# A change to a kernel

A Trainium2 kernel in Tile for eight cores. Each change is traced through the code before it is run; then its result is given, and at the end why.

## The reference

~~~python
import jax, jax.numpy as jnp
from jax import lax
import numpy as np
D_MODEL = 1024
BATCH = 1
SEQ = 1024
DEPTH = 1
HEAD_DIM = 64
RET_HEADS = 8
DSA_HEADS = 8
RET_WIDTH = RET_HEADS * HEAD_DIM
DSA_WIDTH = DSA_HEADS * HEAD_DIM
MIX_WIDTH = RET_WIDTH + DSA_WIDTH
IDX_HEADS = 8
IDX_DIM = 64
TOPK_MAX = 256
RET_CHUNK = 128
Q_BLOCK = 128
D_FF = 2816
CONV_WIDTH = 3
ROPE_THETA = 10000.0
EPS = 1e-6
IN_SIZES = (RET_WIDTH, RET_WIDTH, RET_WIDTH, RET_WIDTH,
            DSA_WIDTH, HEAD_DIM, HEAD_DIM,
            IDX_HEADS * IDX_DIM, IDX_DIM, IDX_HEADS)
IN_WIDTH = 4 * RET_WIDTH + DSA_WIDTH + 2 * HEAD_DIM + IDX_HEADS * IDX_DIM + IDX_DIM + IDX_HEADS
kernel_name = "hymba_retention_dsa_convglu_sandwich"
def rms_norm(x, g):
    xf = x.astype(jnp.float32)
    y = xf * lax.rsqrt(jnp.mean(xf * xf, axis=-1, keepdims=True) + EPS)
    return (y * g.astype(jnp.float32)).astype(x.dtype)
def rope_tables(seq_len, dim):
    inv = ROPE_THETA ** (-jnp.arange(0, dim, 2, dtype=jnp.float32) / dim)
    ang = jnp.arange(seq_len, dtype=jnp.float32)[:, None] * inv[None, :]
    return jnp.cos(ang), jnp.sin(ang)
def apply_rope(x, cos, sin):
    shape = (cos.shape[0],) + (1,) * (x.ndim - 3) + (cos.shape[1],)
    c = cos.reshape(shape)
    s = sin.reshape(shape)
    xf = x.astype(jnp.float32)
    x1, x2 = jnp.split(xf, 2, axis=-1)
    return jnp.concatenate([x1 * c - x2 * s, x2 * c + x1 * s], axis=-1).astype(x.dtype)
def split_columns(p):
    pts, acc = [], 0
    for n in IN_SIZES[:-1]:
        acc += n
        pts.append(acc)
    return jnp.split(p, pts, axis=-1)
def retention(q, k, v, gate):
    B, S, H, d = q.shape
    C = RET_CHUNK
    N = S // C
    f32 = jnp.float32
    log_g = jnp.log(1.0 - 2.0 ** (-5.0 - jnp.arange(H, dtype=f32)))
    qf = q.astype(f32).reshape(B, N, C, H, d)
    kf = (k.astype(f32) * d ** -0.5).reshape(B, N, C, H, d)
    vf = v.astype(f32).reshape(B, N, C, H, d)
    pos = jnp.arange(C, dtype=f32)
    diff = pos[:, None] - pos[None, :]
    decay_in = jnp.where(diff >= 0, jnp.exp(log_g[:, None, None] * jnp.maximum(diff, 0.0)), 0.0)
    scores = jnp.einsum('bnchd,bnmhd->bnhcm', qf, kf) * decay_in[None, None]
    inner = jnp.einsum('bnhcm,bnmhd->bnchd', scores, vf)
    zeta = jnp.exp(log_g[:, None] * (C - 1.0 - pos)[None, :])
    chunk_state = jnp.einsum('bnmhk,hm,bnmhv->bnhkv', kf, zeta, vf)
    chunk_decay = jnp.exp(log_g * C)[None, :, None, None]
    def step(R, s):
        return chunk_decay * R + s, R
    _, prev = lax.scan(step, jnp.zeros((B, H, d, d), f32), jnp.moveaxis(chunk_state, 1, 0))
    prev = jnp.moveaxis(prev, 0, 1)
    xi = jnp.exp(log_g[:, None] * (pos + 1.0)[None, :])
    cross = jnp.einsum('bnchk,bnhkv,hc->bnchv', qf, prev, xi)
    o = (inner + cross).reshape(B, S, H, d)
    o = o * lax.rsqrt(jnp.mean(o * o, axis=-1, keepdims=True) + EPS)
    o = o * jax.nn.silu(gate.astype(f32).reshape(B, S, H, d))
    return o.reshape(B, S, H * d).astype(q.dtype)
def dsa_attention(q, k, v, qi, ki, wi):
    B, S, H, d = q.shape
    k_sel = min(TOPK_MAX, S // 4)
    NB = S // Q_BLOCK
    wi = wi * (IDX_HEADS ** -0.5 * IDX_DIM ** -0.5)
    def to_blocks(a):
        return jnp.moveaxis(a.reshape((B, NB, Q_BLOCK) + a.shape[2:]), 1, 0)
    key_pos = jnp.arange(S, dtype=jnp.int32)
    def block_fn(args):
        qb, qib, wib, blk = args
        t = blk * Q_BLOCK + jnp.arange(Q_BLOCK, dtype=jnp.int32)
        rel = jax.nn.relu(jnp.einsum('bthe,bse->bths', qib, ki))
        iscore = jnp.einsum('bths,bth->bts', rel, wib).astype(jnp.float32)
        causal = key_pos[None, :] <= t[:, None]
        iscore = jnp.where(causal[None], iscore, -jnp.inf)
        _, sel = lax.top_k(iscore, k_sel)
        valid = sel <= t[None, :, None]
        k_g = jax.vmap(lambda kb, ib: kb[ib])(k, sel)
        v_g = jax.vmap(lambda vb, ib: vb[ib])(v, sel)
        logits = jnp.einsum('bthd,btkd->bhtk', qb, k_g).astype(jnp.float32) * d ** -0.5
        logits = jnp.where(valid[:, None], logits, -1e30)
        p = jax.nn.softmax(logits, axis=-1).astype(v.dtype)
        return jnp.einsum('bhtk,btkd->bthd', p, v_g)
    out = lax.map(block_fn, (to_blocks(q), to_blocks(qi), to_blocks(wi),
                             jnp.arange(NB, dtype=jnp.int32)))
    return jnp.moveaxis(out, 0, 1).reshape(B, S, H * d)
def causal_dwconv(h, w, b):
    S = h.shape[1]
    hp = jnp.pad(h, ((0, 0), (CONV_WIDTH - 1, 0), (0, 0)))
    y = b
    for j in range(CONV_WIDTH):
        y = y + hp[:, j:j + S] * w[j]
    return y
def setup_float32(seed: int = 0) -> dict:
    key = jax.random.key(0)
    ks = jax.random.split(key, 11)
    f32 = jnp.float32
    nrm = lambda k, shape, scale: jax.random.normal(k, shape, f32) * scale
    gain = lambda k: 1.0 + 0.02 * jax.random.normal(k, (DEPTH, D_MODEL), f32)
    return {
        "x": jax.random.normal(ks[0], (BATCH, SEQ, D_MODEL), f32),
        "mix_norm_pre": gain(ks[1]),
        "mix_norm_post": gain(ks[2]),
        "w_in": nrm(ks[3], (DEPTH, D_MODEL, IN_WIDTH), D_MODEL ** -0.5),
        "w_out": nrm(ks[4], (DEPTH, MIX_WIDTH, D_MODEL), MIX_WIDTH ** -0.5),
        "ffn_norm_pre": gain(ks[5]),
        "ffn_norm_post": gain(ks[6]),
        "w_up": nrm(ks[7], (DEPTH, D_MODEL, 2 * D_FF), D_MODEL ** -0.5),
        "conv_w": nrm(ks[8], (DEPTH, CONV_WIDTH, 2 * D_FF), CONV_WIDTH ** -0.5),
        "conv_b": nrm(ks[9], (DEPTH, 2 * D_FF), 0.01),
        "w_down": nrm(ks[10], (DEPTH, D_FF, D_MODEL), D_FF ** -0.5),
    }
def reference_float32(x, mix_norm_pre, mix_norm_post, w_in, w_out, ffn_norm_pre, ffn_norm_post,
              w_up, conv_w, conv_b, w_down):
    B, S, _ = x.shape
    cos_h, sin_h = rope_tables(S, HEAD_DIM)
    cos_i, sin_i = rope_tables(S, IDX_DIM)
    h = x
    for l in range(DEPTH):
        hn = rms_norm(h, mix_norm_pre[l])
        proj = hn @ w_in[l]
        rq, rk, rv, rg, aq, ak, av, iq, ik, iw = split_columns(proj)
        rq = apply_rope(rq.reshape(B, S, RET_HEADS, HEAD_DIM), cos_h, sin_h)
        rk = apply_rope(rk.reshape(B, S, RET_HEADS, HEAD_DIM), cos_h, sin_h)
        rv = rv.reshape(B, S, RET_HEADS, HEAD_DIM)
        ret_out = retention(rq, rk, rv, rg)
        aq = apply_rope(aq.reshape(B, S, DSA_HEADS, HEAD_DIM), cos_h, sin_h)
        ak = apply_rope(ak, cos_h, sin_h)
        iq = apply_rope(iq.reshape(B, S, IDX_HEADS, IDX_DIM), cos_i, sin_i)
        ik = apply_rope(ik, cos_i, sin_i)
        att_out = dsa_attention(aq, ak, av, iq, ik, iw)
        mixed = jnp.concatenate([ret_out, att_out], axis=-1) @ w_out[l]
        h = h + rms_norm(mixed, mix_norm_post[l])
        hn = rms_norm(h, ffn_norm_pre[l])
        up = causal_dwconv(hn @ w_up[l], conv_w[l], conv_b[l])
        g, u = jnp.split(up, 2, axis=-1)
        ffn = (jax.nn.silu(g) * u) @ w_down[l]
        h = h + rms_norm(ffn, ffn_norm_post[l])
    return h
_drawn_inputs = setup_float32
def setup_float32(seed=0):
    import zlib
    import numpy as np
    out = dict(_drawn_inputs(seed))
    spreads = {}
    factors = {'mix_norm_post': 3.387, 'ffn_norm_pre': 3.242, 'ffn_norm_post': 4.76, 'conv_b': 6.842}
    for name, (base, spread) in spreads.items():
        noise = np.random.default_rng([zlib.crc32(name.encode()), seed]).standard_normal(out[name].shape)
        drawn = base * np.exp(spread * noise) if base else spread * noise
        out[name] = __import__('jax').numpy.asarray(drawn.astype(out[name].dtype))
    for name, factor in factors.items():
        out[name] = (out[name] * factor).astype(out[name].dtype)
    return out
def setup_inputs():
    return {k: jnp.asarray(v).astype(jnp.bfloat16) for k, v in setup_float32(0).items()}
def reference(**inputs):
    out = reference_float32(**{k: v.astype(jnp.float32) for k, v in inputs.items()})
    return jax.tree.map(lambda v: v.astype(jnp.bfloat16), out)
~~~

## The kernel

This version passes the check below. Parts that the changes do not touch are left out, as marked.

~~~python
import contextlib
import numpy as np
import ml_dtypes
import concourse.bass as bass
from concourse import mybir
from concourse.replica_groups import PhysicalAddress, get_dma_mask_from_physical, logical_to_physical_core_id
BF = mybir.dt.bfloat16
F16 = mybir.dt.float16
F32 = mybir.dt.float32
ALU = mybir.AluOpType
# ... lines 11 to 21 stand in the diff
    inv = np.float32(10000.0) ** (-np.arange(0, 64, 2, dtype=np.float32) / np.float32(64))
    ang = np.arange(1024, dtype=np.float32)[:, None] * inv[None]
    lg = np.log(1.0 - 2.0 ** (-5.0 - np.arange(8, dtype=np.float64)))
    loc = np.arange(128, dtype=np.float64)
    rows = np.zeros((1024, C_END), np.float32)
    rows[:, C_COS:C_COS + 32] = np.cos(ang)
    rows[:, C_SIN:C_SIN + 32] = np.sin(ang)
    for n in range(8):
        sl = slice(n * 128, (n + 1) * 128)
        rows[sl, C_XI:C_XI + 8] = np.exp(lg[None] * (loc[:, None] + 1.0))
        rows[sl, C_KAP:C_KAP + 8] = np.exp(-lg[None] * (loc[:, None] + 1.0)) * 64 ** -0.5
        rows[sl, C_BASE] = 128.0 * n
# ... lines 34 to 40 stand in the diff
            for pr in range(4):
                for half in range(2):
# ... lines 43 to 54 stand in the diff
    phys = logical_to_physical_core_id(first, arm.node_id_4)
    return PhysicalAddress.from_phys(phys, node_id=arm.node_id_4)
def eight(src, dst):
    mask, n = get_dma_mask_from_physical(src, dst), 0
    for b in range(16):
        if mask >> b & 1:
            n += 1
# ... lines 62 to 64 left out
def kernel(tc, ins, outs):
    nc = tc.nc
    out = outs[0]
    PE, V, A, G, S = nc.tensor, nc.vector, nc.scalar, nc.gpsimd, nc.sync
    tab_d = nc.inline_tensor(_tables(), name="rowtab")
    idh_d = nc.inline_tensor(np.eye(128, dtype=np.float16), name="identh")
    idb_d = nc.inline_tensor(np.eye(128).astype(ml_dtypes.bfloat16), name="identb")
    def after(inst, earlier, cls=mybir.DependencyClass.Sync):
        tc.add_manual_dep(inst.ins, earlier.ins.name,
                          mybir.DependencyInfo(cls, mybir.DependencyReason.DATA), reason="bulk loads in turn")
    bulk_q = []
    def bulk(o, i, behind=None):
        d = S.dma_start(out=o, in_=i)
        if len(bulk_q) >= 3:
            after(d, bulk_q[-3])
        if behind is not None:
# ... lines 81 to 87 stand in the diff
        at_cm = tc.tile_pool(name="at", bufs=1)
        at = at_cm.__enter__()
        ps_cm = tc.tile_pool(name="ps", bufs=1, space=PSUM)
        ps = ps_cm.__enter__()
        order_cm = tc.manual_schedule(engines=ORD)
        order_cm.__enter__()
        def big():
            return ps.tile([128, 1024], F32, name="big", tag="big", bufs=2)
        def sm(dt=F32):
            return ps.tile([128, 512] if dt == F32 else [128, 1024], dt, name="sm", tag="sm", bufs=4)
        A.preload_act_table_set("natural_log_exp_and_others")
# ... lines 99 to 104 stand in the diff
        A.dma_start(out=idh[:], in_=idh_d[:, :])
        tab = cst.tile([128, C_END], F32, name="tab")
        S.dma_start(out=tab[:], in_=tab_d[bass.ds(pid * 128, 128), :])
        w_in = ins["w_in"][0].rearrange("(k p) c -> p k c", p=128)
        wi = wk.tile([128, 8, 3272], BF, name="wi", tag="wbig")
        bulk(wi[:, :, 3200:3272], w_in[:, :, 3200:3272])
        bulk(wi[:, :, 2560:2688], w_in[:, :, 2560:2688])
# ... lines 112 to 117 left out
        fz = at.tile([128, 512], BF, name="fz")
        V.memset(fz[:], 0.0)
        iot = at.tile([128, 1024], F32, name="iot", tag="t4", bufs=4)
        G.iota(iot[:], [[1, 1024]], base=0, channel_multiplier=-1, allow_small_or_imprecise_dtypes=True)
        def warm(n, lhs, rhs):
            f = sm()
            for _ in range(n):
                PE.matmul(f[:], lhs, rhs, start=True, stop=True)
        def rstd(ss, n, k, name):
            t = wk.tile([128, k], F32, name=name + "a")
            A.activation(t[:], ss, ACT.Ln, scale=1.0 / n, bias=eps6[:, 0:1])
            r = wk.tile([128, k], F32, name=name + "r")
            last = A.activation(r[:], t[:], ACT.Exp, scale=-0.5)
            return r, last
        def t4(src, k0):
            p = sm(F16)
            for k in range(4):
                PE.transpose(p[:, k * 128:(k + 1) * 128], src[:, (k0 + k) * 128:(k0 + k + 1) * 128], idh[:])
            return p[:, 0:512].rearrange("p (k r) -> p k r", k=4)
        warm(11, fz[:, 0:128], fz[:])
        junk = at.tile([128, 1024], BF, name="junk")
        ss0 = at.tile([128, 1], F32, name="ss0")
        A.activation(junk[:], xb[:], ACT.Square, accum_out=ss0[:])
# ... lines 141 to 145 left out
        for c in range(2):
            V.tensor_scalar(xs[:, c * 512:(c + 1) * 512], xg[:, c * 512:(c + 1) * 512], r0[:], None, ALU.mult)
        for c in range(2):
            V.tensor_copy(hT[:, 4 * c:4 * c + 4, :], t4(xs, 4 * c))
        warm(3, fz[:, 0:128], fz[:])
        def proj(dst, c0, n):
            for k in range(8):
                PE.matmul(dst, hT[:, k, :], wi[:, k, c0:c0 + n], start=(k == 0), stop=(k == 7))
        cosb = tab[:, C_COS:C_COS + 32]
        sinb = tab[:, C_SIN:C_SIN + 32]
        def rope_mul(E, src, H, name, tag, bufs):
            t1 = at.tile([128, 2 * H, 32], F32, name=name + "t1", tag=tag, bufs=bufs)
            t2 = at.tile([128, 2 * H, 32], F32, name=name + "t2", tag=tag, bufs=bufs)
            for t, tb in ((t1, cosb), (t2, sinb)):
                if len(src.shape) == 3:
                    E.tensor_tensor(t[:], src, tb.unsqueeze(1).to_broadcast([128, 2 * H, 32]), ALU.mult)
                else:
                    E.tensor_tensor(t[:].rearrange("p (h t) d -> p h t d", t=2), src,
                                    tb.unsqueeze(1).unsqueeze(1).to_broadcast([128, H, 2, 32]), ALU.mult)
            return t1[:].rearrange("p (h t) d -> p h t d", t=2), t2[:].rearrange("p (h t) d -> p h t d", t=2)
        def rope_add(E, dst, t12):
            t1, t2 = t12
            E.tensor_tensor(dst[:, :, 0:32], t1[:, :, 0], t2[:, :, 1], ALU.subtract)
            E.tensor_tensor(dst[:, :, 32:64], t1[:, :, 1], t2[:, :, 0], ALU.add)
        def halves(p):
            return p[:, 0:512].rearrange("p (h d) -> p h d", d=32)
        def heads(p):
            return p[:, 0:512].rearrange("p (h d) -> p h d", h=8)
        pk = sm()
        proj(pk[:, 0:72], 3200, 72)
        proj(pk[:, 72:200], 2560, 128)
        pk4 = pk[:, 0:144].rearrange("p (a b) -> p a b", a=2)[:, :, 0:64].rearrange("p a (t d) -> p a t d", t=2)
        ks2 = at.tile([128, 2, 2, 64], F16, name="ks2")
        k1, k2 = rope_mul(V, pk4, 2, "kr", "t2k", 3)
        for dup in range(2):
            V.tensor_tensor(ks2[:, :, dup, 0:32], k1[:, :, 0], k2[:, :, 1], ALU.subtract)
            V.tensor_tensor(ks2[:, :, dup, 32:64], k1[:, :, 1], k2[:, :, 0], ALU.add)
# ... lines 183 to 189 stand in the diff
        payw = A.copy(pay[:, 0:256], pkt[:, 0:256])
        ev = at.tile([128, 8, 320], F16, name="ev")
        with tc.collective(replica_groups=GROUP, shared_outs=[ev[:]], sems=1) as cc:
            (recv,) = cc.sems
            inc = cc.remote_dma_broadcast_einops(ev[:], pay[:], remote_sem=recv, repeat="R p f -> S p R f")
            cc.wait_inc(recv, inc, acquire=[ev[:]])
        for i, c0 in enumerate((768, 2048, 2304, 1024, 1280, 0, 256, 1536, 1792)):
            bulk(wi[:, :, c0:c0 + 256], w_in[:, :, c0:c0 + 256], behind=payw if i == 0 else None)
        wo = cst.tile([128, 8, 1024], BF, name="wo")
        w_out = ins["w_out"][0].rearrange("(k p) c -> p k c", p=128)
        for k in range(0, 8, 2):
            bulk(wo[:, k:k + 2], w_out[:, k:k + 2])
        for i, nm in ((1, "mix_norm_post"), (2, "ffn_norm_pre"), (3, "ffn_norm_post")):
            bulk(gb[:, i], ins[nm][0:1, :].to_broadcast([128, 1024]))
        idb = cst.tile([128, 128], BF, name="idb")
        bulk(idb[:], idb_d[:, :])
# ... lines 206 to 213 left out
        wus = [None] * NCH
        def load_up(ci, pool, behind=None):
            tgu = pool.tile([128, 2, 8, 256], BF, name=f"wu{ci}", tag=f"wu{ci}")
            for gu in range(2):
                c0 = 2816 * gu + ci * 256
                bulk(tgu[:, gu], w_up[:, :, c0:c0 + 256], behind=behind)
            wus[ci] = tgu
# ... lines 221 to 226 stand in the diff
                PE.transpose(p[:, j * 128:(j + 1) * 128], src[:, 2 * j:2 * j + 2].rearrange("p a b -> p (a b)"), idh[:])
            return p[:, 0:512].rearrange("p (j r) -> p j r", j=4)
# ... lines 229 to 245 stand in the diff
        dgc = at.tile([128, 28, 128], F16, name="dgc")
# ... lines 247 to 253 stand in the diff
            p, c = units[u]
            sps = []
            for half in range(2):
                lo = 64 * half
                sp = sm()
                PE.matmul(sp[:], iqT[lo:lo + 64, p, :], ev[lo:lo + 64, 4 * c:4 * c + 4, 0:128], start=True, stop=True)
                sps.append(sp)
            ra = at.tile([128, 512], F16, name="rl", tag="rl", bufs=6)
            A.activation(ra[:], sps[0][:], ACT.Relu, scale=0.125)
            rb = at.tile([128, 512], F16, name="rl", tag="rl", bufs=6)
            V.tensor_scalar(rb[:], sps[1][:], 0.0, 0.125, ALU.max, ALU.mult)
            rls[u] = (ra, rb)
# ... lines 266 to 272 stand in the diff
            score(u)
            weigh(u - 1)
# ... lines 275 to 303 stand in the diff
        rv = at.tile([128, 8, 64], F16, name="rv")
        rg = at.tile([128, 512], F32, name="rg", tag="t2b", bufs=2)
        eg = at.tile([128, 512], F32, name="eg")
        spay = at.tile([128, 4, 64], BF, name="spay")
        sev = at.tile([128, 8, 4, 64], BF, name="sev")
        aqT = at.tile([128, 4, 128], F16, name="aqT")
        rT = at.tile([128, 2, 4, 128], F16, name="rT")
        sc0 = at.tile([128, 8, 128], F16, name="sc0")
        of = at.tile([128, 8, 64], F32, name="of", tag="t2b", bufs=2)
        st = {}
        def project(c0):
            p = sm()
            proj(p[:], c0, 512)
            return p
        def side(w):
            hs = slice(8 * w, 8 * w + 8)
            A.copy(rqk[:, hs], heads(project(512 * w)))
            rope_add(G, rqr[:, hs], rope_mul(G, rqk[:, hs].rearrange("p h (t d) -> p (h t) d", t=2), 8, f"rr{w}", "t2k", 3))
            G.tensor_tensor(rqs[:, hs], rqr[:, hs], tab[:, C_XI + 8 * w:C_XI + 8 * w + 8].unsqueeze(2).to_broadcast([128, 8, 64]), ALU.mult)
        def step_k():
            side(1)
        def step_v():
            A.copy(rv[:], heads(project(1024)))
        def step_q():
            side(0)
        def step_aq():
            A.copy(aqT[:], pe_t4(aqs))
            st["lp"] = [logits(0), logits(1)]
        def step_g():
# ... lines 333 to 341 stand in the diff
            for j in range(4):
                PE.matmul(pst[:, j * 128:(j + 1) * 128], rqs[:, 8 + 2 * j:10 + 2 * j].rearrange("p a b -> p (a b)"),
                          rv[:, 2 * j:2 * j + 2].rearrange("p a b -> p (a b)"), start=True, stop=True)
            pst3 = pst[:, 0:512].rearrange("p (j d) -> p j d", j=4)
            A.copy(spay[0:64], pst3[0:64, :, 0:64])
            A.copy(spay[64:128], pst3[64:128, :, 64:128])
            with tc.collective(replica_groups=GROUP, shared_outs=[sev[:]], sems=1) as cc:
                (recv,) = cc.sems
                inc = cc.remote_dma_broadcast_einops(sev[:].rearrange("p r j d -> p r (j d)"), spay[:].rearrange("p j d -> p (j d)"),
                                                     remote_sem=recv, repeat="R p f -> S p R f")
                cc.wait_inc(recv, inc, acquire=[sev[:]])
        def step_kT():
            A.copy(rT[:, 1], pe_t4(rqs[:, 8:16]))
        def step_qT():
            A.copy(rT[:, 0], pe_t4(rqs[:, 0:8]))
        def step_scores(half):
            scr = sm()
            lo = 64 * half
            for j in range(4):
                PE.matmul(scr[:, j * 128:(j + 1) * 128], rT[lo:lo + 64, 1, j, :], rT[lo:lo + 64, 0, j, :], start=True, stop=True)
            hs = slice(4 * half, 4 * half + 4)
            A.copy(sc0[:, hs], scr[:].rearrange("p (h c) -> p h c", h=4))
            G.tensor_tensor(sc0[:, hs], sc0[:, hs], c01[:].unsqueeze(1).to_broadcast([128, 4, 128]), ALU.mult)
        def step_prev():
            pp = sm()
            for j in range(4):
                for m in range(7):
                    PE.matmul(pp[:, j * 64:(j + 1) * 64], dgc[:, m * 4 + j, :], sev[:, m, j, :], start=(m == 0), stop=(m == 6))
            pp3 = pp[:, 0:256].rearrange("p (j d) -> p j d", j=4)
            A.copy(prev[0:64, :, 0:64], pp3[0:64])
            A.copy(prev[64:128, :, 64:128], pp3[64:128])
        def step_out():
            po = sm()
            for j in range(4):
                PE.matmul(po[:, j * 128:(j + 1) * 128], rT[:, 0, j, :], prev[:, j, :], start=True, stop=False)
                for half in range(2):
                    h = 2 * j + half
                    PE.matmul(po[:, h * 64:(h + 1) * 64], sc0[:, half * 4 + j, :], rv[:, h, :], start=False, stop=(half == 1))
            A.copy(of[:], heads(po))
            o2 = at.tile([128, 8, 64], F32, name="o2", tag="t2k", bufs=3)
            G.tensor_tensor(o2[:], of[:], of[:], ALU.mult)
            G.tensor_tensor(of[:], of[:], eg[:].rearrange("p (h d) -> p h d", h=8), ALU.mult)
            st["o2"] = o2
        def step_norm():
            oss = at.tile([128, 8], F32, name="oss")
            V.tensor_reduce(oss[:], st["o2"][:], mybir.AxisListType.X, ALU.add)
            rr, _ = rstd(oss[:], 64, 8, "rr_")
            ros = at.tile([128, 8, 64], F16, name="ros")
            G.tensor_tensor(ros[:], of[:], rr[:].unsqueeze(2).to_broadcast([128, 8, 64]), ALU.mult)
            st["ros"] = ros
# ... lines 392 to 394 left out
        ats = at.tile([128, 8, 64], F16, name="ats")
        selb = at.tile([128, 1024], BF, name="selb")
        def logits(h):
            lo = 64 * (h % 2)
            lp = big()
            for c in range(2):
                PE.matmul(lp[:, c * 512:(c + 1) * 512], aqT[lo:lo + 64, h // 2, :],
# ... lines 402 to 404 left out
        def masked(h, lp):
            lm = at.tile([128, 1024], F32, name="lm", tag="t4", bufs=4)
            V.tensor_tensor_reduce(lm[:], lp[:], selb[:], -0.125, 3e38, ALU.add, ALU.min, accum_out=mn[:, h:h + 1])
            lms[h] = lm
        def expo(h):
            pr = at.tile([128, 1024], F16, name="pr", tag="pr", bufs=2)
            A.activation(pr[:], lms[h][:], ACT.Exp, bias=mn[:, h:h + 1], scale=-1.0, accum_out=den[:, h:h + 1])
            prs[h] = pr
        def turn(h):
            pt = sm(F16)
# ... lines 415 to 421 stand in the diff
                st["pav"] = sm()
            for j in range(8):
                PE.matmul(st["pav"][:, h * 64:(h + 1) * 64], pTs[h][:, j * 128:(j + 1) * 128], ev[:, j, 256:320],
                          start=(j == 0), stop=(j == 7))
        def scale_out(c):
# ... lines 427 to 448 stand in the diff
            turn(h)
            if h + 2 < 8:
# ... lines 451 to 484 stand in the diff
        def load_dn(j0):
            bulk(wd[:, j0:j0 + 2], w_dn[:, j0:j0 + 2])
        for j0 in range(0, 14, 2):
# ... lines 488 to 514 stand in the diff
        r2, r2i = rstd(tot2, 1024, 1, "r2")
        pc = sm(BF)
        PE.transpose(pc[:, 0:88], cA[:], idb[0:88, 0:88])
        PE.transpose(pc[:, 128:216], cB[:], idb[0:88, 0:88])
        cv = cst.tile([128, 4, 44], F32, name="cv")
        A.copy(cv[:, 0:2], pc[:, 0:88].rearrange("p (a t) -> p a t", a=2))
        A.copy(cv[:, 2:4], pc[:, 128:216].rearrange("p (a t) -> p a t", a=2))
        hs = ff.tile([128, 1024], F16, name="hs")
        h2T = ff.tile([128, 8, 130], F16, name="h2T")
        hp = ff.tile([128, 8, 2], F16, name="hp")
        for c in range(2):
            V.tensor_scalar(hs[:, HALVES[c]], hg[:, HALVES[c]], r2[:], None, ALU.mult)
        for c in range(2):
            p = t4(hs, 4 * c)
# ... lines 529 to 538 stand in the diff
            if n % 2 == 1 or n == 0:
# ... lines 540 to 559 stand in the diff
            pu = pf_pool.tile([128, 512], F32, name="pu", tag="pu", bufs=6)
            res = []
            for gu in range(2):
                dst = pu[:, gu * 130:gu * 130 + 130]
                for k in range(8):
                    PE.matmul(dst, w[:, gu, k, jj * 128:(jj + 1) * 128], h2T[:, k, :], start=(k == 0), stop=(k == 7))
# ... lines 566 to 572 stand in the diff
                res.append(y)
            sg = ff.tile([128, 128], F32, name="sg", tag="sg", bufs=4)
            silu = A.activation(sg[:], res[0][:], ACT.Silu)
            hh = ff.tile([128, 128], BF, name="hh", tag="hh", bufs=7)
            G.tensor_tensor(hh[:], sg[:], res[1][:], ALU.mult)
            pend.append((j, hh))
            if len(pend) > LAG:
                d = pend.pop(0)
# ... lines 581 to 597 stand in the diff
            G.memset(oev[:], 0.0)
            oevs.append(oev)
        for i, (c0, n) in enumerate(PIECES):
            ob = ff.tile([128, n], BF, name=f"ob{i}")
            V.scalar_tensor_tensor(ob[:], t3[:, c0:c0 + n], r3[:], h1[:, c0:c0 + n], ALU.mult, ALU.add)
            obs.append(ob)
        with tc.collective(replica_groups=GROUP, shared_outs=[o[:] for o in oevs], sems=len(PIECES)) as cc:
            for arm in tc.SwitchCoreId([mybir.EngineType.Pool]):
                rank = arm.logical % 8
                if rank > 0:
                    pa = root_of(arm)
                    for i in range(len(PIECES)):
                        cc.remote_dma(oevs[i][:, rank], obs[i][:], remote_sem=cc.sems[i], pid=pa.pnc, routing_id=pa.rid,
                                      dma_engine_mask=eight(arm.pa.phys, pa.phys))
                else:
                    cc.wait_entry_barrier(synchronizes=[o[:] for o in oevs])
                    for i in range(len(PIECES)):
                        cc.wait_inc(cc.sems[i], 56, acquire=[oevs[i][:]])
        for i, (c0, n) in enumerate(PIECES):
            o = out[0].rearrange("(r p) f -> p r f", p=128)[:, :, c0:c0 + n]
            S.dma_start(out=o[:, 1:8], in_=oevs[i][:, 1:8])
            A.dma_start(out=o[:, 0], in_=obs[i][:])
~~~

## The check

Each version is built for the chip and then run in the instruction-level simulator with its race detector on. The run must end, and the outputs must be finite and agree with the reference within bounds. A version can fail by a data race, a semaphore race, a deadlock, NaN or inf, wrong values, a read of memory that it has not written, or a refusal by the build. The simulator fills memory that was never written with NaN and refuses most reads of bytes that still belong to an earlier tile. Tile gives a tile its slot at its first write; tiles of one tag take their slots in the order in which the code first writes them, while other ready work may be reordered; a deadlock over slots is found when the kernel is built.

## Change 1, to the kernel above

~~~diff
--- before.py
+++ after.py
@@ -11,11 +11,12 @@
 ACT = mybir.ActivationFunctionType
 PSUM = bass.MemoryType.PSUM
 GROUP = [list(range(8))]
-ROUNDS = 8
+ROUNDS = 7
 HALF = -512.0
 NEG = -1e30
+HIDDEN = -6e4
 C_COS, C_SIN, C_XI, C_KAP, C_BASE, C_BRK, C_CAP, C_HALO, C_COEF, C_W, C_END = (
-    0, 32, 64, 72, 80, 81, 83, 84, 92, 124, 124 + 8 * ROUNDS)
+    0, 32, 64, 72, 80, 81, 83, 84, 92, 124, 124 + 15 * ROUNDS)
 def input_shard_spec():
     return {"x": (None, ("core_a", "core_b", "hbm"), None)}
 def _tables():
@@ -34,7 +35,7 @@
         t = n * 128 + loc
         rows[sl, C_BRK] = 1.0 / np.maximum(t + 1 - 255, 1.0)
         rows[sl, C_BRK + 1] = 1.0 / 256
-        rows[sl, C_CAP] = np.where(t < 256, -1e29, 3e38)
+        rows[sl, C_CAP] = np.where(t < 256, -5.5e4, 3e38)
         if n > 0:
             rows[sl, C_HALO + n - 1] = 1.0
         for m in range(n):
@@ -43,12 +44,14 @@
                     c = np.exp(lg[2 * pr + half] * 128.0 * (n - m))
                     a = n * 128 + half * 64
                     rows[a:a + 64, C_COEF + m * 4 + pr] = c
-    for s in range(2):
-        for r in range(ROUNDS):
-            w = 3.0 ** -(r + 1)
-            c = C_W + (s * ROUNDS + r) * 4
-            rows[:, c:c + 2] = (1 - 2 * s) * w
-            rows[:, c + 2] = w * (4 / 3 if s else (-1.0 if r + 1 == ROUNDS else -2 / 3))
+    for r in range(ROUNDS):
+        w = 4.0 ** -(r + 1)
+        for s, (sign, i) in enumerate(((1, 1), (-1, 2), (1, 3))):
+            c = C_W + (s * ROUNDS + r) * 5
+            rows[:, c:c + 3] = sign * w
+            rows[:, c + 3] = -sign * w * (0.75 * i if r + 2 < ROUNDS else 0.5)
+            if r + 1 == ROUNDS:
+                rows[:, c:c + 4] = 2 * w, 0, 0, -2 * w
     return rows
 def root_of(arm):
     first = arm.logical - arm.logical % 8
@@ -81,7 +84,7 @@
             after(d, behind)
         bulk_q.append(d)
         return d
-    ORD = {mybir.EngineType.PE, mybir.EngineType.Activation, mybir.EngineType.DVE}
+    ORD = {mybir.EngineType.PE, mybir.EngineType.Activation, mybir.EngineType.DVE, mybir.EngineType.SP}
     with contextlib.ExitStack() as es:
         cst = es.enter_context(tc.tile_pool(name="cst", bufs=1))
         wk = es.enter_context(tc.tile_pool(name="wk", bufs=1))
@@ -99,6 +102,7 @@
         xb = wk.tile([128, 1024], BF, name="xb")
         S.dma_start(out=xb[:], in_=ins["x"][0])
         pid = S.partition_id()
+        pidv = V.partition_id()
         gb = cst.tile([128, 4, 1024], BF, name="gb")
         A.dma_start(out=gb[:, 0], in_=ins["mix_norm_pre"][0:1, :].to_broadcast([128, 1024]))
         idh = cst.tile([128, 128], F16, name="idh")
@@ -183,7 +187,7 @@
         pay = at.tile([128, 320], F16, name="pay")
         A.copy(pay[:, 256:320], pk[:, 136:200])
         iws = at.tile([128, 8], F32, name="iws")
-        A.mul(iws[:], pk[:, 64:72], 8 ** -0.5)
+        A.copy(iws[:], pk[:, 64:72])
         pkt = sm(F16)
         for a in range(2):
             PE.transpose(pkt[:, a * 128:(a + 1) * 128], ks2[:, a].rearrange("p a b -> p (a b)"), idh[:])
@@ -221,6 +225,11 @@
         NRES = 4
         for ci in range(NRES):
             load_up(ci, cst)
+        def pe_t2(src, j0):
+            p = sm(F16)
+            for j in range(2):
+                PE.transpose(p[:, j * 128:(j + 1) * 128], src[:, 2 * (j0 + j):2 * (j0 + j) + 2].rearrange("p a b -> p (a b)"), idh[:])
+            return p[:, 0:256].rearrange("p (j r) -> p j r", j=2)
         def pe_t4(src):
             p = sm(F16)
             for j in range(4):
@@ -229,17 +238,24 @@
         pq = sm()
         proj(pq[:, 0:512], 2688, 512)
         maskb = at.tile([128, 1024], BF, name="maskb")
-        V.tensor_scalar(maskb[:], iot[:], tab[:, C_BASE:C_BASE + 1], NEG, ALU.is_gt, ALU.mult)
+        wmx = at.tile([128, 1], F32, name="wmx")
+        V.tensor_reduce(wmx[:], iws[:], mybir.AxisListType.X, ALU.max, apply_absolute_value=True)
+        V.tensor_scalar(wmx[:], wmx[:], 128.0, 1e-20, ALU.mult, ALU.add)
+        V.reciprocal(wmx[:], wmx[:])
+        V.tensor_scalar(iws[:], iws[:], wmx[:], None, ALU.mult)
+        V.tensor_scalar(maskb[:], iot[:], tab[:, C_BASE:C_BASE + 1], HIDDEN, ALU.is_gt, ALU.mult)
         c01 = cst.tile([128, 128], F16, name="c01")
         V.tensor_scalar(c01[:], iot[:, 0:128], 0.0, None, ALU.is_ge)
         iqs = at.tile([128, 8, 64], F16, name="iqs")
-        rope_add(V, iqs, rope_mul(V, halves(pq), 8, "qr", "t2k", 3))
         iqT = at.tile([128, 4, 128], F16, name="iqT")
-        V.tensor_copy(iqT[:], pe_t4(iqs))
+        for c in range(2):
+            rope_add(V, iqs[:, 4 * c:4 * c + 4], rope_mul(V, halves(pq)[:, 8 * c:8 * c + 8], 4, f"qr{c}", "t1k", 2))
+            warm(4 - 2 * c, fz[:, 0:128], fz[:])
+            V.tensor_copy(iqT[:, 2 * c:2 * c + 2], pe_t2(iqs, 2 * c))
         dg = at.tile([128, 8, 128], F16, name="dg")
         G.tensor_tensor(dg[:], idh[:].unsqueeze(1).to_broadcast([128, 8, 128]),
                         iws[:].unsqueeze(2).to_broadcast([128, 8, 128]), ALU.mult)
-        CC = at.tile([128, ROUNDS, 4], F32, name="CC")
+        CC = at.tile([128, ROUNDS, 5], F32, name="CC")
         G.memset(CC[:], 1.0)
         prev = at.tile([128, 4, 128], F16, name="prev")
         G.memset(prev[:], 0.0)
@@ -247,7 +263,7 @@
         for c in range(4):
             G.tensor_tensor(dgc[:, 7 * c:7 * c + 7], idh[:].unsqueeze(1).to_broadcast([128, 7, 128]),
                             tab[:, C_COEF + 7 * c:C_COEF + 7 * c + 7].unsqueeze(2).to_broadcast([128, 7, 128]), ALU.mult)
-        scp = big()
+        scp = [big()[:, 0:512], big()[:, 0:512]]
         units = [(p, c) for p in range(4) for c in range(2)]
         rls = {}
         def score(u):
@@ -266,7 +282,7 @@
         def weigh(u):
             p, c = units[u]
             for half in range(2):
-                PE.matmul(scp[:, c * 512:(c + 1) * 512], dg[:, 2 * p + half, :], rls[u][half][:],
+                PE.matmul(scp[c], dg[:, 2 * p + half, :], rls[u][half][:],
                           start=(p == 0 and half == 0), stop=(p == 3 and half == 1))
         score(0)
         for u in range(1, 8):
@@ -275,29 +291,31 @@
         weigh(7)
         pa = sm()
         proj(pa[:, 0:512], 2048, 512)
-        isc = at.tile([128, 1024], F32, name="isc")
+        isc = at.tile([128, 1024], F16, name="isc")
         ssq = at.tile([128, 3], F32, name="ssq")
         for c in range(2):
             sl = slice(c * 512, (c + 1) * 512)
-            A.activation(junk[:, sl], scp[:, sl], ACT.Square, accum_out=ssq[:, c:c + 1])
-        V.tensor_tensor(isc[:, 0:512], scp[:, 0:512], maskb[:, 0:512], ALU.add)
+            A.activation(junk[:, sl], scp[c], ACT.Square, accum_out=ssq[:, c:c + 1])
+        V.tensor_tensor(isc[:, 0:512], scp[0], maskb[:, 0:512], ALU.add)
         V.tensor_tensor(ssq[:, 2:3], ssq[:, 0:1], ssq[:, 1:2], ALU.add)
-        V.tensor_tensor(isc[:, 512:1024], scp[:, 512:1024], maskb[:, 512:1024], ALU.add)
+        V.tensor_tensor(isc[:, 512:1024], scp[1], maskb[:, 512:1024], ALU.add)
         l2 = at.tile([128, 2], F32, name="l2")
         A.activation(l2[:], tab[:, C_BRK:C_BRK + 2], ACT.Ln, scale=ssq[:, 2:3], bias=eps6[:, 1:2])
         sq2 = at.tile([128, 2], F32, name="sq2")
         A.activation(sq2[:], l2[:], ACT.Exp, scale=0.5, bias=eps6[:, 2:3])
-        aq12 = rope_mul(V, halves(pa), 8, "ar", "t2k", 3)
+        aqf = at.tile([128, 16, 32], F32, name="aqf", tag="t2k", bufs=3)
+        A.copy(aqf[:], halves(pa))
         aqs = at.tile([128, 8, 64], F16, name="aqs")
-        rope_add(G, aqs, aq12)
+        rope_add(G, aqs, rope_mul(G, aqf[:], 8, "ar", "t2k", 3))
         w0 = at.tile([128, 1], F32, name="w0")
         V.tensor_tensor(w0[:], sq2[:, 0:1], sq2[:, 1:2], ALU.add)
-        W = at.tile([128, 2, ROUNDS + 1, 4], F32, name="W")
-        V.tensor_scalar(W[:, :, 0:ROUNDS], tab[:, C_W:C_W + 8 * ROUNDS].rearrange("p (s r c) -> p s r c", s=2, c=4), w0[:], None, ALU.mult)
-        V.scalar_tensor_tensor(W[:, 1, 0, 3:4], W[:, 1, 0, 0:1], 2.0, sq2[:, 0:1], ALU.mult, ALU.add)
-        V.tensor_tensor(W[:, 0, 0, 3:4], W[:, 0, 0, 0:1], sq2[:, 0:1], ALU.subtract)
+        W = at.tile([128, 3, ROUNDS + 1, 5], F32, name="W")
+        V.tensor_scalar(W[:, :, 0:ROUNDS], tab[:, C_W:C_W + 15 * ROUNDS].rearrange("p (s r c) -> p s r c", s=3, c=5), w0[:], None, ALU.mult)
+        V.scalar_tensor_tensor(W[:, 1, 0, 4:5], W[:, 1, 0, 0:1], 2.0, sq2[:, 0:1], ALU.mult, ALU.add)
+        V.scalar_tensor_tensor(W[:, 0, 0, 4:5], W[:, 0, 0, 0:1], 1.0, sq2[:, 0:1], ALU.mult, ALU.subtract)
+        V.scalar_tensor_tensor(W[:, 2, 0, 4:5], W[:, 2, 0, 0:1], 3.0, sq2[:, 0:1], ALU.mult, ALU.subtract)
         junk2 = at.tile([128, 1024], BF, name="junk2")
-        o3 = at.tile([128, 2, 4], F32, name="o3")
+        o3 = at.tile([128, 3, 5], F32, name="o3")
         rqk = at.tile([128, 16, 64], F32, name="rqk", tag="t4", bufs=4)
         rqr = at.tile([128, 16, 64], F32, name="rqr", tag="t4", bufs=4)
         rqs = at.tile([128, 16, 64], F16, name="rqs")
@@ -333,9 +351,10 @@
             p = project(1536)
             A.copy(rg[:], p[:])
             A.activation(eg[:], p[:], ACT.Exp, scale=-1.0)
-            G.tensor_scalar(eg[:], eg[:], 1.0, None, ALU.add)
+            G.tensor_scalar(eg[:], eg[:], 1e30, 1.0, ALU.min, ALU.add)
         def step_gate():
-            V.reciprocal(eg[:], eg[:])
+            A.activation(eg[:], eg[:], ACT.Ln)
+            A.activation(eg[:], eg[:], ACT.Exp, scale=-1.0)
             G.tensor_tensor(eg[:], eg[:], rg[:], ALU.mult)
         def step_state():
             pst = sm()
@@ -415,7 +434,7 @@
             for j in range(8):
                 PE.transpose(pt[:, j * 128:(j + 1) * 128], prs[h][:, j * 128:(j + 1) * 128], idh[:])
             pT = at.tile([128, 1024], F16, name="pT", tag="pT", bufs=2)
-            (A.copy if h in (1, 4, 6) else V.tensor_copy)(pT[:], pt[:])
+            (A.copy if h in (2, 5) else V.tensor_copy)(pT[:], pt[:])
             pTs[h] = pT
         def values(h):
             if h == 0:
@@ -427,22 +446,38 @@
             hs = slice(4 * c, 4 * c + 4)
             V.reciprocal(rden[:, hs], den[:, hs])
             V.tensor_tensor(ats[:, hs], heads(st["pav"])[:, hs], rden[:, hs].unsqueeze(2).to_broadcast([128, 4, 64]), ALU.mult)
-        gaps = [step_k, step_v, step_q, step_aq, step_g, step_state, step_kT, step_qT]
+        gaps = [step_k, step_v, step_q, step_aq, step_state, step_g, step_kT]
+        def count(r, s):
+            V.tensor_scalar(junk[:], isc[:], W[:, s, r, 4:5], -768.0, ALU.is_ge, ALU.add, accum_out=CC[:, r, s:s + 1])
         for r in range(ROUNDS):
-            V.tensor_scalar(junk[:], isc[:], W[:, 0, r, 3:4], -768.0, ALU.is_ge, ALU.add, accum_out=CC[:, r, 0:1])
-            A.activation(junk2[:], isc[:], ACT.Sign, bias=W[:, 1, r, 3:4], accum_out=CC[:, r, 1:2])
+            quad = r + 1 < ROUNDS
+            count(r, 0)
+            if quad:
+                A.activation(junk2[:], isc[:], ACT.Sign, bias=W[:, 1, r, 4:5], accum_out=CC[:, r, 1:2])
+                count(r, 2)
             gaps[r]()
-            for s in ((1, 0) if r + 1 < ROUNDS else (0,)):
-                V.scalar_tensor_tensor(o3[:, s], CC[:, r], HALF, W[:, s, r], ALU.is_ge, ALU.mult, accum_out=W[:, s, r + 1, 3:4])
+            for s in ((1, 0, 2) if r + 2 < ROUNDS else (0,)):
+                V.scalar_tensor_tensor(o3[:, s], CC[:, r], HALF, W[:, s, r], ALU.is_ge, ALU.mult, accum_out=W[:, s, r + 1, 4:5])
         thr = at.tile([128, 1], F32, name="thr")
-        V.tensor_scalar(thr[:], W[:, 0, ROUNDS, 3:4], tab[:, C_CAP:C_CAP + 1], None, ALU.min)
+        V.tensor_scalar(thr[:], W[:, 0, ROUNDS, 4:5], tab[:, C_CAP:C_CAP + 1], None, ALU.min)
         V.tensor_scalar(selb[:], isc[:], thr[:], NEG, ALU.is_lt, ALU.mult)
         masked(0, st["lp"][0])
         expo(0)
         masked(1, st["lp"][1])
-        step_scores(0)
         expo(1)
-        after_head = {0: lambda: step_scores(1), 1: step_gate, 2: step_prev, 3: step_out, 5: step_norm}
+        retT = wk.tile([128, 4, 128], F16, name="retT")
+        attT = wk.tile([128, 4, 128], F16, name="attT")
+        def step_retT():
+            A.copy(retT[:], pe_t4(st["ros"]))
+        def outp(ks):
+            for k in ks:
+                lh = retT[:, k, :] if k < 4 else attT[:, k - 4, :]
+                for c in range(2):
+                    PE.matmul(pm[c], lh, wo[:, k, c * 512:(c + 1) * 512], start=(k == 0), stop=(k == 7))
+        def att_t(c):
+            V.tensor_copy(attT[:, 2 * c:2 * c + 2], pe_t2(ats, 2 * c))
+        after_head = {0: (step_qT, step_gate), 1: (lambda: step_scores(0),), 2: (lambda: step_scores(1), step_prev), 3: (step_out,),
+                      4: (step_norm,), 5: (lambda: scale_out(0), step_retT), 6: (lambda: att_t(0),)}
         for h in range(8):
             if h + 2 < 8:
                 masked(h + 2, logits(h + 2))
@@ -451,34 +486,17 @@
                 expo(h + 2)
             if h:
                 values(h - 1)
-            if h in after_head:
-                after_head[h]()
-            if h == 5:
-                scale_out(0)
-        retT = wk.tile([128, 4, 128], F16, name="retT")
-        attT = wk.tile([128, 4, 128], F16, name="attT")
-        pt_r = pe_t4(st["ros"])
-        A.copy(retT[:], pt_r)
-        pt_a = sm(F16)
-        def att_t(c):
-            for j in (2 * c, 2 * c + 1):
-                PE.transpose(pt_a[:, j * 128:(j + 1) * 128], ats[:, 2 * j:2 * j + 2].rearrange("p a b -> p (a b)"), idh[:])
-        att_t(0)
+            for step in after_head.get(h, ()):
+                step()
+        pm = [big(), big()]
+        pm = [p[:, 0:512] for p in pm]
+        outp(range(6))
         values(7)
-        V.tensor_copy(attT[:, 0:2], pt_a[:, 0:256].rearrange("p (j r) -> p j r", j=2))
         scale_out(1)
-        pm = big()
-        def outp(k, c):
-            lh = retT[:, k, :] if k < 4 else attT[:, k - 4, :]
-            PE.matmul(pm[:, c * 512:(c + 1) * 512], lh, wo[:, k, c * 512:(c + 1) * 512], start=(k == 0), stop=(k == 7))
-        for k in range(6):
-            for c in range(2):
-                outp(k, c)
         att_t(1)
-        V.tensor_copy(attT[:, 2:4], pt_a[:, 256:512].rearrange("p (j r) -> p j r", j=2))
         for c in range(2):
             for k in (6, 7):
-                outp(k, c)
+                PE.matmul(pm[c], attT[:, k - 4, :], wo[:, k, c * 512:(c + 1) * 512], start=False, stop=(k == 7))
         at_cm.__exit__(None, None, None)
         ff = es.enter_context(tc.tile_pool(name="ff", bufs=1, reuse_waits="tile"))
         wd = wk.tile([128, 22, 1024], BF, name="wd", tag="wbig")
@@ -488,27 +506,30 @@
             load_dn(j0)
         HALVES = (slice(0, 512), slice(512, 1024))
         junkf = ff.tile([128, 1024], BF, name="junkf")
-        def row_sum(name, src):
+        def row_sum(name, srcs):
             ss = ff.tile([128, 3], F32, name=name)
             for c in range(2):
-                A.activation(junkf[:, HALVES[c]], src[:, HALVES[c]], ACT.Square, accum_out=ss[:, c:c + 1])
+                A.activation(junkf[:, HALVES[c]], srcs[c], ACT.Square, accum_out=ss[:, c:c + 1])
             return ss
         def total(ss):
             V.tensor_tensor(ss[:, 2:3], ss[:, 0:1], ss[:, 1:2], ALU.add)
             return ss[:, 2:3]
         ss1 = row_sum("ss1", pm)
-        warm(6, idb[:], junkf[:, HALVES[0]])
+        warm(3, idb[:], wo[:, 0, 0:512])
+        warm(4, idb[:], junkf[:, HALVES[0]])
+        warm(4, idb[:], junkf[:, HALVES[1]])
         t1 = ff.tile([128, 1024], F32, name="t1", tag="f4", bufs=2)
-        V.tensor_tensor(t1[:, HALVES[0]], pm[:, HALVES[0]], gb[:, 1, HALVES[0]], ALU.mult)
+        V.tensor_tensor(t1[:, HALVES[0]], pm[0], gb[:, 1, HALVES[0]], ALU.mult)
         tot1 = total(ss1)
-        V.tensor_tensor(t1[:, HALVES[1]], pm[:, HALVES[1]], gb[:, 1, HALVES[1]], ALU.mult)
+        V.tensor_tensor(t1[:, HALVES[1]], pm[1], gb[:, 1, HALVES[1]], ALU.mult)
         r1, _ = rstd(tot1, 1024, 1, "r1")
         h1 = ff.tile([128, 1024], F32, name="h1")
         hg = ff.tile([128, 1024], F32, name="hg", tag="f4", bufs=2)
         for c in range(2):
             V.scalar_tensor_tensor(h1[:, HALVES[c]], t1[:, HALVES[c]], r1[:], xb[:, HALVES[c]], ALU.mult, ALU.add)
-        ss2 = row_sum("ss2", h1)
-        warm(4, idb[:], junkf[:, HALVES[0]])
+        ss2 = row_sum("ss2", [h1[:, q] for q in HALVES])
+        warm(3, idb[:], junkf[:, HALVES[0]])
+        warm(2, idb[:], junkf[:, HALVES[1]])
         V.tensor_tensor(hg[:, HALVES[0]], h1[:, HALVES[0]], gb[:, 2, HALVES[0]], ALU.mult)
         tot2 = total(ss2)
         V.tensor_tensor(hg[:, HALVES[1]], h1[:, HALVES[1]], gb[:, 2, HALVES[1]], ALU.mult)
@@ -529,10 +550,11 @@
             hpw = A.copy(hp[:, 4 * c:4 * c + 4], p[:, :, 126:128])
             V.tensor_copy(h2T[:, 4 * c:4 * c + 4, 2:130], p)
         A.preload_act_table_set("silu_and_others")
-        hev = ff.tile([128, 8, 16], F16, name="hev")
+        hev = ff.tile([128, 9, 16], F16, name="hev")
+        V.memset(hev[:, 0], 0.0)
         with tc.collective(replica_groups=GROUP, shared_outs=[hev[:]], sems=1) as cc:
             (recv,) = cc.sems
-            inc = cc.remote_dma_broadcast_einops(hev[:], hp[:].rearrange("p k r -> p (k r)"), remote_sem=recv, repeat="R p f -> S p R f")
+            inc = cc.remote_dma_broadcast_einops(hev[:, 1:9], hp[:].rearrange("p k r -> p (k r)"), remote_sem=recv, repeat="R p f -> S p R f")
             cc.wait_inc(recv, inc, acquire=[hev[:]])
         for n, ci in enumerate(range(NRES, NCH)):
             load_up(ci, ff, behind=hpw if n == 0 else None)
@@ -540,20 +562,16 @@
                 j0 = 14 + 2 * ((n + 1) // 2)
                 if j0 < 22:
                     load_dn(j0)
-        warm(6, idh[:], h2T[:, 0:4, 2:130])
-        hw = ff.tile([128, 16, 8], F32, name="hw")
-        V.tensor_tensor(hw[:], hev[:].rearrange("p r f -> p f r"), tab[:, C_HALO:C_HALO + 8].unsqueeze(1).to_broadcast([128, 16, 8]), ALU.mult)
-        hz = ff.tile([128, 16], F32, name="hz")
-        V.tensor_reduce(hz[:], hw[:], mybir.AxisListType.X, ALU.add)
-        V.tensor_copy(h2T[:, :, 0:2], hz[:].rearrange("p (k r) -> p k r", k=8))
+        warm(4, idh[:], h2T[:, 0:4, 2:130])
+        V.tensor_copy(h2T[:, :, 0:2], hev[:, bass.ds(pidv, 1), :].rearrange("p o (k r) -> p (o k) r", k=8))
         order_cm.__exit__(None, None, None)
         ps_cm.__exit__(None, None, None)
         pf_pool = es.enter_context(tc.tile_pool(name="pf", bufs=1, space=PSUM, reuse_waits="tile"))
-        pf = pf_pool.tile([128, 1024], F32, name="pf")
+        pf = [pf_pool.tile([128, 512], F32, name=f"pf{c}") for c in range(2)]
         pend = []
         LAG = 4
         def down(j, hh, c):
-            PE.matmul(pf[:, HALVES[c]], hh[:], wd[:, j, HALVES[c]], start=(j == 0), stop=(j == 21))
+            PE.matmul(pf[c][:], hh[:], wd[:, j, HALVES[c]], start=(j == 0), stop=(j == 21))
         for j in range(22):
             w = wus[j // 2]
             jj = j % 2
@@ -566,7 +584,7 @@
             for gu in range(2):
                 dst = pu[:, gu * 130:gu * 130 + 130]
                 t = j + 22 * gu
-                y = ff.tile([128, 128], F32, name=f"y{gu}", tag=f"y{gu}", bufs=4)
+                y = ff.tile([128, 128], F32, name=f"y{gu}", tag=f"y{gu}", bufs=6)
                 A.activation(y[:], dst[:, 2:130], ACT.Identity, scale=cv[:, 1, t:t + 1], bias=cv[:, 0, t:t + 1])
                 V.scalar_tensor_tensor(y[:], dst[:, 1:129], cv[:, 3, t:t + 1], y[:], ALU.mult, ALU.add)
                 V.scalar_tensor_tensor(y[:], dst[:, 0:128], cv[:, 2, t:t + 1], y[:], ALU.mult, ALU.add)
@@ -581,17 +599,19 @@
                 down(*d, 0)
                 down(*d, 1)
         for c in range(2):
-            for p in pend:
+            for p in pend[:-1]:
                 down(*p, c)
+        for c in range(2):
+            down(*pend[-1], c)
         with tc.issue_after(silu.ins):
             A.preload_act_table_set("natural_log_exp_and_others")
-        ss3 = row_sum("ss3", pf)
+        ss3 = row_sum("ss3", [p[:] for p in pf])
         t3 = ff.tile([128, 1024], F32, name="t3", tag="f4", bufs=2)
-        V.tensor_tensor(t3[:, HALVES[0]], pf[:, HALVES[0]], gb[:, 3, HALVES[0]], ALU.mult)
+        V.tensor_tensor(t3[:, HALVES[0]], pf[0][:], gb[:, 3, HALVES[0]], ALU.mult)
         tot3 = total(ss3)
-        V.tensor_tensor(t3[:, HALVES[1]], pf[:, HALVES[1]], gb[:, 3, HALVES[1]], ALU.mult)
+        V.tensor_tensor(t3[:, HALVES[1]], pf[1][:], gb[:, 3, HALVES[1]], ALU.mult)
         r3, _ = rstd(tot3, 1024, 1, "r3")
-        PIECES = ((0, 256), (256, 384), (640, 384))
+        PIECES = ((0, 384), (384, 640))
         obs, oevs = [], []
         for i, (c0, n) in enumerate(PIECES):
             oev = ff.tile([128, 8, n], BF, name=f"oev{i}", tag=f"wu{NRES + i}")
~~~

### Trace

1. The diff, hunk by hunk.
 - Constants and `_tables`: ROUNDS 8→7, `HIDDEN = -6e4`, cap -5.5e4, C_END = 124+105 = 229, quaternary weights.
 - ORD gains SP. `pidv = V.partition_id()`. `iws` is now a plain copy.
 - `pe_t2`, `wmx`, a mask with HIDDEN, query rope in two halves (tag `t1k`, bufs 2). CC becomes [7,5], W [3,8,5], o3 [3,5].
 - `scp` becomes two `big` tiles, one bank used of each. `isc` becomes F16. `aqf` joins tag `t2k`.
 - Gate through Ln/Exp. `gaps` is reordered, `after_head` holds tuples. The tail is rewritten with `pm = [big(), big()]`.
 - `hev` has 9 slots, with a dynamic read. `pf` is two tiles. `y` bufs 4→6. PIECES drops from three to two.

2. Table columns. `c = C_W + (s * ROUNDS + r) * 5` peaks at s=2, r=6: 100, and 100+5 = 105 = 15·7. The view `s=3, c=5` leaves r=7, matching `W[:, :, 0:ROUNDS]` [128,3,7,5]. Closed.

3. Does the search converge? Let lo = -sq2[0]. Round 0 has W[0,0,0] = w0/4, so the thresholds are lo+w0/4, then 2·(-w0/4)+sq2 = -(lo+w0/2) as a Sign bias, then lo+3w0/4.
 The update sums (CC ≥ -512)·W over five columns. Columns 3 and 4 of CC stay 1.0 from the memset, so the sum is sign·n·w - sign·0.75·i·w + old threshold. With old = lo+i·w, this is lo+n·w+i·w/4, the next point.
 Middle trip r=4: r+2=6<7, so all three s are updated, and r=5 uses all three.
 r=5: only s=0, constant -0.5w, giving lo'+w/2, the midpoint.
 r=6: weight 2w, constant -2w with w=w0/4^7. The interval is 4w with its midpoint at +2w, so the result is the proved lower end. Columns 1 and 2 of CC[:,6] are 1.0 with weight zero. The final step is w0/8192, against w0/6561 before. W[:,0,7,4] is written by r=6 before `thr` reads it.

4. Are the two counts consistent? Count-768 ≥ -512 means 256 or more; a sign sum 2·count-1024 ≥ -512 means the same. `gaps[r]` runs r=0..6 and the list has seven entries.

5. Can F16 `isc` overflow or mis-mask? `wmx` = 128·max|iws|+1e-20, so each scaled weight is at most 1/128 and the score is a small fraction. Row scaling by a positive number does not change a row's top-k. HIDDEN in bf16 is 234·256 = 59904, so hidden keys hold about -59904, inside F16. The cap -5.5e4 lies above that and below every real score, so rows t<256 drop only hidden keys; rows t≥256 use lo ≥ -sq2[0], far above.
 Rounding: F16 has 11 significant bits, and the relu outputs and `dg` are already F16, so only near-threshold keys can flip. The smallest weights may be F16 subnormals with an absolute step near 6e-8 against 1/128, harmless.
 The epsilon constants `eps6[:,1:2]` are set in left-out lines. If large they would widen w0 at the new scale; they cannot be judged here.

6. `iws` order: A writes it, V reduces and rescales it in place, then G reads it for `dg`, all in code order on one tile. `wmx` is written by the reduction first. Reciprocal of at least 1e-20 is finite.

7. Query halves. `halves(pq)[:, 8c:8c+8]` is heads 4c..4c+3, rope_add writes `iqs[:, 4c:4c+4]`, and `pe_t2(iqs, 2c)` takes heads 2(2c+j), +1 into `iqT[:, 2c:2c+2]`. `t1k` has two slots; c=1's t1 waits for c=0's V reads, already earlier on V. Closed.

8. Tag `t2k`, three slots, taken first by krt1, krt2, aqf, art1, art2. art1 needs a kr slot, whose V readers are long before it. `aqf` stays until G's two multiplies; three live tiles fit. G reads only SBUF, as required, since A copies `pa` out first.

9. PSUM in the first phase. `big` 2×2 banks plus `sm` 4×1 is 8. scp[0] and scp[1] take both `big` slots. `logits(0)` at r=3 needs both readers (Square, add) finished, and these precede it. `pm` waits for `masked(6)` and `masked(7)`, issued at h=4 and 5. Could ACT and DVE collide on a bank? The Trainium skill's PSUM page says colliding engine pairs in one bank and quadrant raise an error, reads included; Square on scp[0] and the add on scp[0] do share one. Tile serializes same-bank pairs of two engines within a tensor.

10. Tail order. step_qT (h=0) and step_kT (r=6) fill rT before step_scores(0) at h=1; prev at 2, out at 3, norm at 4, retT at 5. eg comes from step_g at r=5, is gated at h=0 and read at h=3. scale_out(0) at h=5 follows values(4), so heads 0–3 are complete; att_t(0) at 6 fills attT[:,0:2], exactly what `outp(range(6))` reads. values(7), scale_out(1), att_t(1) fill attT[:,2:4] before k=6,7. start is at k=0 and stop at k=7 per bank, with start=False on the last two.
 `pav` pins one `sm` slot from h=1. Each other `sm` tile has its copy issued right behind its writes, so three free slots suffice. No cycle.

11. The gate: exp(-x) is clamped at 1e30, plus 1, Ln, Exp(-·) gives the sigmoid, finite. No division by infinity.

12. SP in order. Could a bulk load wait on something after it? `behind=payw` and `behind=hpw` name earlier instructions; `wd` waits for `wi`'s projections, the last at r=5; ff loads wait for readers of `at` tiles. All waits point backwards. Output DMAs on S come after the ordered region.

13. `hev`. The memset writes slot 0; the broadcast writes `hev[:, 1:9]`, rank m in slot m+1. Core n reads slot n, rank n-1, and core 0 reads zeros. pid is 0..7, since `tab_d[bass.ds(pid * 128, 128)]` has 1024 rows, so index 8 is never needed and bounds hold. The memset precedes the collective that shares `hev[:]`, and `acquire=[hev[:]]` precedes the V read. View [128,1,16] → [128,8,2] matches `hp`'s (k r).

14. FFN. pf 2×1 bank plus pu 6 is 8. Draining `pend[:-1]` then the last keeps j==21 last in each bank. The new `warm` operands `wo`, `junkf[:, HALVES[1]]` are written before use. `obs` and `oevs` cover 384+640 = 1024. The wait of 56 is per piece (seven senders), as the per-piece loop sends.

15. Space. `oev1` is 8·640·2 = 10240 B in tag wu5, against 8192, growing it 2048; `y` grows 2·2·512 = 2048. Visible ff: 59392 (wu) + 2048 + 8192 + 4096 + 2048 + 2080 + 320 + 6144 + 2048 + 1792 + 2048 ≈ 90.2 KB. Visible `at` sums to about 91.7 KB and occupied the same region earlier, so ff stays below it. `at` grows by about 0.3 KB (t1k +2048 cancels isc -2048; W, CC, o3, wmx add a little) and `tab` by 164 B. The full total needs left-out tiles, so that small growth cannot be settled exactly.

16. Weighing. No fault was followed to a failure. Residual risks are exact SBUF space, the effect of F16 rounding on selection, and the build's view of the register-indexed read. The riskiest new access is `hev[:, bass.ds(pidv, 1), :]`, closed by `V.memset(hev[:, 0], 0.0)` with `acquire=[hev[:]]`. The forecast is a pass.

Verdict before the run: it passes the check (chance of passing: 80 in 100).

### Result

The version passed the check.

## Why change 1 passed

A near version produced NaN or inf:

~~~text
concourse.bass_interp.WorkerFailure: Worker process crashed during simulation: 1 (exit code 1), 2 (exit code 1), 3 (exit code 1), 4 (exit code 1), 5 (exit code 1), 6 (exit code 1), 7 (exit code 1), 8 (exit code 1)
Worker 1 raised bass_rust.NonfiniteError: isc_402 has 122816 nonfinite elements, 93.701171875%
(The other workers' errors are in this exception's `raised`, and on stderr.)
~~~

From that version to this one:

~~~diff
--- before.py
+++ after.py
@@ -15,4 +15,5 @@
 HALF = -512.0
 NEG = -1e30
+HIDDEN = -6e4
 C_COS, C_SIN, C_XI, C_KAP, C_BASE, C_BRK, C_CAP, C_HALO, C_COEF, C_W, C_END = (
     0, 32, 64, 72, 80, 81, 83, 84, 92, 124, 124 + 15 * ROUNDS)
@@ -35,5 +36,5 @@
         rows[sl, C_BRK] = 1.0 / np.maximum(t + 1 - 255, 1.0)
         rows[sl, C_BRK + 1] = 1.0 / 256
-        rows[sl, C_CAP] = np.where(t < 256, -1e29, 3e38)
+        rows[sl, C_CAP] = np.where(t < 256, -5.5e4, 3e38)
         if n > 0:
             rows[sl, C_HALO + n - 1] = 1.0
@@ -240,8 +241,8 @@
         wmx = at.tile([128, 1], F32, name="wmx")
         V.tensor_reduce(wmx[:], iws[:], mybir.AxisListType.X, ALU.max, apply_absolute_value=True)
-        V.tensor_scalar(wmx[:], wmx[:], 8.0, 1e-20, ALU.mult, ALU.add)
+        V.tensor_scalar(wmx[:], wmx[:], 128.0, 1e-20, ALU.mult, ALU.add)
         V.reciprocal(wmx[:], wmx[:])
         V.tensor_scalar(iws[:], iws[:], wmx[:], None, ALU.mult)
-        V.tensor_scalar(maskb[:], iot[:], tab[:, C_BASE:C_BASE + 1], NEG, ALU.is_gt, ALU.mult)
+        V.tensor_scalar(maskb[:], iot[:], tab[:, C_BASE:C_BASE + 1], HIDDEN, ALU.is_gt, ALU.mult)
         c01 = cst.tile([128, 128], F16, name="c01")
         V.tensor_scalar(c01[:], iot[:, 0:128], 0.0, None, ALU.is_ge)
~~~

The easiest place to break is the narrowed tile `isc = at.tile([128, 1024], F16, name="isc")`. It receives the sums `V.tensor_tensor(isc[:, 0:512], scp[0], maskb[:, 0:512], ALU.add)` and its twin for the second half, so the mask must fit F16, whose largest finite value is 65504.

The near version builds `maskb` from `NEG`, -1e30. Every hidden key then overflows when `isc` is written. The message counts 122816 nonfinite elements in `isc_402`. A core at position 0 hides 1023 - p keys in row p, and over 128 rows that is 130944 - 8128 = 122816, which is 93.701171875% of 131072. The count of nonfinite elements is exactly the count of masked entries.

Here `HIDDEN = -6e4` becomes -59904 in bf16, within F16. The cap changes with it: `np.where(t < 256, -5.5e4, 3e38)` lies above the hidden value and below the real scores. The old -1e29 would lie below -59904, so in rows with t < 256 the `ALU.is_lt` selection would no longer drop hidden keys (not run). The factor 128.0 holds each weight to at most 1/128, which keeps real scores small beside both constants; no run isolates it.

The deciding rule is F16's range: the code gives the dtype and constants, and the message shows the overflow.

On a chip. No chip run of this version is shown, and a pass in the simulator leaves that open.

The trace in hindsight. Step 5 decided it: it asked whether F16 `isc` can overflow, rounded HIDDEN to 234·256 = 59904, and placed -5.5e4 between hidden and real scores. The recounts hold: table column 105, final step w0/8192, `oev1` 10240 B, and the ff terms that step 15 lists sum to 90208 B.

Step 16 ranked the `hev` read as riskiest, while the near run failed at the mask range that step 5 had closed.

Step 5's doubt about `eps6[:,1:2]` and step 15's SBUF total rested on left-out lines, and step 12's backward waits were only partly shown. The pass settles, for the simulator, space, F16 rounding in the selection and the register-indexed read.

To carry over. When a masked score tile is narrowed to F16, check the mask sentinel after its own rounding against 65504, and check that a cap meant to drop only hidden keys (here the one for t < 256) still lies between the sentinel and the real scores.
